# A change to a kernel

A Trainium2 kernel in raw Bass. Each change is traced through the code before it is run; then its result is given, and at the end why.

## The inputs

From the reference program:

~~~python
D_MODEL = 1024
BATCH = 1
SEQ = 128
DEPTH = 2
DEC_BATCH = 1
DEC_SEQ = 256
PAST_LEN = 128
GRID_W = 64
HEAD_DIM = 64
NA_HEADS = 4
NA_WIDTH = NA_HEADS * HEAD_DIM
NA_WIN_ROWS = 8
NA_WIN_COLS = 16
NA_QBLK_COLS = 16
NA_KBLK_COLS = NA_QBLK_COLS + NA_WIN_COLS
SC_WIDTH = 256
DA_HEADS = 4
DA_DIM = 64
DA_QK_WIDTH = 2 * DA_HEADS * DA_DIM
DA_V_WIDTH = DA_HEADS * 2 * DA_DIM
MIX_WIDTH = NA_WIDTH + SC_WIDTH + DA_V_WIDTH
IN_WIDTH = 3 * NA_WIDTH + 3 * SC_WIDTH + 2 * DA_QK_WIDTH + DA_V_WIDTH
IN_SPLITS = (NA_WIDTH, 2 * NA_WIDTH, 3 * NA_WIDTH,
             3 * NA_WIDTH + SC_WIDTH, 3 * NA_WIDTH + 2 * SC_WIDTH, 3 * NA_WIDTH + 3 * SC_WIDTH,
             3 * NA_WIDTH + 3 * SC_WIDTH + DA_QK_WIDTH, 3 * NA_WIDTH + 3 * SC_WIDTH + 2 * DA_QK_WIDTH)
QBLK = 128
ROPE_BASE = 10000.0
N_EXPERTS = 16
N_EXPERT_GROUPS = 4
EXPERTS_PER_GROUP = N_EXPERTS // N_EXPERT_GROUPS
TOP_K = 2
D_EXPERT = 256
DEEPNORM_ALPHA = (2 * DEPTH) ** 0.25
LN_EPS = 1e-5
def setup_inputs(seed: int = 0) -> dict:
    key = jax.random.key(seed)
    def nrm(i, shape, std):
        return jax.random.normal(jax.random.fold_in(key, i), shape, jnp.float32) * std
    D = D_MODEL
    return {
        "x_prompt": nrm(0, (BATCH, SEQ, D), 1.0),
        "x_sample": nrm(1, (DEC_BATCH, DEC_SEQ, D), 1.0),
        "cache_na_k": nrm(2, (DEC_BATCH, DEPTH, PAST_LEN, NA_HEADS, HEAD_DIM), 1.0),
        "cache_na_v": nrm(3, (DEC_BATCH, DEPTH, PAST_LEN, NA_HEADS, HEAD_DIM), 1.0),
        "cache_da_k": nrm(4, (DEC_BATCH, DEPTH, PAST_LEN, 2 * DA_HEADS, DA_DIM), 1.0),
        "cache_da_v": nrm(5, (DEC_BATCH, DEPTH, PAST_LEN, DA_HEADS, 2 * DA_DIM), 1.0),
        "c": nrm(6, (DEC_BATCH, D), 1.0),
        "c_ctx": nrm(7, (D,), 1.0),
        "w_mod": nrm(8, (DEPTH, D, 6 * D), 0.5 * D ** -0.5),
        "b_mod": nrm(9, (DEPTH, 6 * D), 0.02),
        "w_in": nrm(10, (DEPTH, D, IN_WIDTH), D ** -0.5),
        "na_rel_bias": nrm(11, (DEPTH, NA_HEADS, 2 * NA_WIN_ROWS - 1, 2 * NA_WIN_COLS - 1), 0.1),
        "sc_conv_w": nrm(12, (DEPTH, 3, SC_WIDTH), 3 ** -0.5),
        "sc_conv_b": nrm(13, (DEPTH, SC_WIDTH), 0.02),
        "da_lambda": nrm(14, (DEPTH, 4, DA_DIM), 0.1),
        "da_norm_g": 1.0 + nrm(15, (DEPTH, 2 * DA_DIM), 0.02),
        "w_out": nrm(16, (DEPTH, MIX_WIDTH, D), DEEPNORM_BETA * MIX_WIDTH ** -0.5),
        "ln1_g": 1.0 + nrm(17, (DEPTH, D), 0.02),
        "ln1_b": nrm(18, (DEPTH, D), 0.02),
        "w_router": nrm(19, (D, N_EXPERTS), D ** -0.5),
        "b_router": nrm(20, (N_EXPERTS,), 0.01),
        "moe_w1": nrm(21, (DEPTH, N_EXPERTS, D, D_EXPERT), D ** -0.5),
        "moe_w3": nrm(22, (DEPTH, N_EXPERTS, D, D_EXPERT), D ** -0.5),
        "moe_w2": nrm(23, (DEPTH, N_EXPERTS, D_EXPERT, D), DEEPNORM_BETA * D_EXPERT ** -0.5),
        "ln2_g": 1.0 + nrm(24, (DEPTH, D), 0.02),
        "ln2_b": nrm(25, (DEPTH, D), 0.02),
    }
def setup_inputs(seed=0):
    import zlib
    import numpy as np
    out = dict(_drawn_inputs(seed))
    spreads = {}
    factors = {'cache_na_k': 7.546,
     'cache_na_v': 6.631,
     'na_rel_bias': 64.0,
     'sc_conv_b': 30.94,
     'da_lambda': 4.216,
     'da_norm_g': 28.77,
     'b_router': 2.704}
    for name, (base, spread) in spreads.items():
        noise = np.random.default_rng([zlib.crc32(name.encode()), seed]).standard_normal(out[name].shape)
        drawn = base * np.exp(spread * noise) if base else spread * noise
        out[name] = __import__('jax').numpy.asarray(drawn.astype(out[name].dtype))
    for name, factor in factors.items():
        out[name] = (out[name] * factor).astype(out[name].dtype)
    return out
~~~

## The kernel

This version passes the check below. Parts that the changes do not touch are left out, as marked.

~~~python
from contextlib import ExitStack
import numpy as np
import concourse.bass as bass
from concourse import mybir
ALU = mybir.AluOpType
ACT = mybir.ActivationFunctionType
AX = mybir.AxisListType
F32 = mybir.dt.float32
BF16 = mybir.dt.bfloat16
U32 = mybir.dt.uint32
P = 128
D = 1024
KC = D // P
DEPTH = 2
TILES = 3
T = TILES * P
# ... lines 17 to 24 left out
HALF = 64
BLOCKS = (2 * T - E) // P + E
FEWEST = 2 * TILES
EXPERT = 6144
UP = 4096
BUFS = 4
MOST = (BLOCKS * DEPTH + 2) * 256
SCALE = DH ** -0.5
# ... lines 33 to 36 left out
RING = 8
ITEM = 2048
N_MOD = 6
W_IN0, MODS0, W_OUT0, NEXT0, ITEMS = 0, 12, 28, 32, 40
T_FIRST, T_ACTIVE, T_COUNT, T_LAST, T_NEAR, T_CODE, T_STOP, T_WHO = 0, 1, 2, 3, 4, 5, 21, 22
N_TAB = T_WHO + E
COLS = BLOCKS + 1
# ... lines 44 to 59 left out
SLOT_BANK = {"A": 0, "B": 2, "C": 4, "D": 6, "E": 7}
# ... lines 61 to 84 left out
def psum_plan():
    jobs, at = [], 0
# ... lines 87 to 93 left out
    for i, (kind, h, t) in enumerate(STEPS):
# ... lines 95 to 111 left out
    turn, plan = {s: 0 for s in SLOT_BANK}, {}
# ... lines 113 to 117 left out
def hybrid_step_kernel(nc, walls, experts_in, x_in, cond_in, cache_in, bias_in, conv_in, lam_in, lamc_in, gain_in,
# ... lines 119 to 124 left out
    with ExitStack() as ctx:
        def sb(name, shape, dt=F32):
            return ctx.enter_context(nc.sbuf_tensor(name, shape, dt))
        def sem(name):
            return ctx.enter_context(nc.semaphore(name))
# ... lines 130 to 136 left out
        attn = tail[:, 2 * TILES * D:]
        shared = sb("shared", [P, 7680])
# ... lines 139 to 144 left out
        gate_b = sb("gate_b", [P, 2, D])
        ln_b = sb("ln_b", [P, 2, D])
        wide = sb("wide", [P, 1280])
# ... lines 148 to 161 left out
        head = sb("head", [P, 2 * T])
# ... lines 163 to 168 left out
        st = sb("st", [P, 24])
# ... lines 170 to 178 left out
        rt = sb("rt", [P, 16, TILES * E])
# ... lines 180 to 186 left out
        is_half = sb("is_half", [P, COLS], U32)
        ridx = sb("ridx", [P, 2, TILES], U32)
        tab = sb("tab", [P, N_TAB])
        tabu = sb("tabu", [P, N_TAB], U32)
        from_block = sb("from_block", [P, 2], U32)
        gates = sb("gates", [P, 2, TILES])
        psum = ctx.enter_context(nc.psum_tensor("psum", [P, 8, 512], F32))
        ident = const[:, C_ID:C_ID + P]
        cos_t = const[:, C_COS:C_COS + LAT]
        sin_t = const[:, C_SIN:C_SIN + LAT]
        utri, ones, iota = constb[:, 0:P], constb[:, P:2 * P], constb[:, 2 * P:3 * P]
        xn = act_a
        h2 = shared[:, 0:3072].rearrange("p (t d) -> p t d", t=TILES)
        mix = tail[:, 0:TILES * D].rearrange("p (c t) -> p c t", c=8)
        hT = act_b.rearrange("p (k t) -> p k t", k=KC)
        kT = shared[:, 0:3072].rearrange("p (c t) -> p c t", c=6)
        qT = shared[:, 3072:7680].rearrange("p (c t) -> p c t", c=12)
        spare = v_sb[:, :, :].rearrange("p a b -> p (a b)")
        lead_eq = spare[:, 384:384 + 2 * TILES * P].rearrange("p (c s) -> p c s", c=2 * TILES)
        xg = [spare[:, 1152:2176], shared[:, 3072:4096]]
        xT = shared[:, 1024:2048]
# ... lines 208 to 215 stand in the diff
        free = {s: sem(f"free_{s}") for s in SLOT_BANK}
        dve_done, act_done, pool_done = sem("dve_done"), sem("act_done"), sem("pool_done")
        cond_in_s, const_in_s, router_in_s, layer_in_s = sem("cond_in"), sem("const_in"), sem("router_in"), sem("layer_in")
        x_in_s = [sem(f"x_in{t}") for t in range(TILES)]
# ... lines 220 to 242 left out
        gates_ready, first_gated = sem("gates_ready"), sem("first_gated")
        moe_done = sem("moe_done")
        kind_ready = sem("kind_ready")
        up_in = [sem(f"up_in{q}") for q in range(BUFS)]
        down_in = [sem(f"down_in{q}") for q in range(BUFS)]
        xg_in = [sem(f"xg_in{b}") for b in range(2)]
        gcol_ready = sem("gcol_ready")
# ... lines 250 to 256 stand in the diff
        x_out = sem("x_out")
        def bank(name, n=1):
            b = SLOT_BANK[plan[name][0]]
            return psum[:, b:b + n, :] if n > 1 else psum[:, b, :]
        def claim(eng, L, name):
            slot, turn = plan[name]
            eng.wait_ge(free[slot], L * turns[slot] + turn + 1)
        def produced(ins, name):
            ins.then_inc(full[plan[name][0]], 1)
        def await_product(eng, L, name):
            slot, turn = plan[name]
            eng.wait_ge(full[slot], L * turns[slot] + turn + 1)
        def read_out(ins, name):
            ins.then_inc(free[plan[name][0]], 1)
        def await_read(eng, L, name):
            slot, turn = plan[name]
            eng.wait_ge(free[slot], L * turns[slot] + turn + 2)
# ... lines 274 to 279 left out
        def before_last(L):
            return L.with_bounds(min_val=0, max_val=DEPTH - 2)
        def chain(eng, done):
            at = [0]
            def restart():
                at[0] = 0
                eng.sem_clear(done)
            def link(ins):
                at[0] += 1
# ... lines 289 to 294 stand in the diff
        psA, psB, psC, psD = (psum[:, 0:2, :].rearrange("p a b -> p (a b)"), psum[:, 2, :],
                              psum[:, 4:6, :].rearrange("p a b -> p (a b)"), psum[:, 6, :])
        psD_a, psD_g = (psD.rearrange("p (j v f) -> p j v f", j=2, v=2)[:, :, v, :] for v in range(2))
        passed = {e: sem(f"passed_{e}") for e in ("sp", "pe", "act", "pool")}
        def stop_here(eng, name):
            eng.sem_inc(passed[name], 1)
        block = ctx.enter_context(nc.Block())
        @block.sync
        def _(sp):
# ... lines 304 to 311 left out
            sp.dma_start(wide[:, 0:2 * P], const_in[:, N_KEPT:N_CONST]).then_inc(router_in_s, 16)
            sp.dma_start(routw[:, :, :], router_in).then_inc(router_in_s, 16)
            sp.dma_start(broute[:, :], brouter_in.partition_broadcast(P)).then_inc(router_in_s, 16)
            with sp.Fori(0, DEPTH) as L:
                sp.wait_ge(moe_done, L + 1)
# ... lines 317 to 321 left out
                def fill(L, turn):
                    for s in range(RING):
                        sp.wait_ge(ring_free, L * ITEMS + turn * RING + (s + 1))
                        sp.dma_start(ring[:, s, :], walls[(L * ITEMS + RING) + turn * RING + s]).then_inc(arrived[s], 16)
# ... lines 326 to 356 left out
                for r in range(2, E):
                    q = r % BUFS
                    e = expert(L, r)
                    if r >= BUFS:
                        used = sp.value_load(tabu[0:1, T_CODE + r - BUFS + 1:T_CODE + r - BUFS + 2],
                                             min_val=256, max_val=MOST) // 256
                        sp.wait_ge(up_full, used)
                        stop_here(sp, "sp")
                    with sp.If(active > r):
                        load_up(e, q)
                        if r >= BUFS:
                            sp.wait_ge(down_full, used)
                            stop_here(sp, "sp")
                        load_down(e, q)
                    with sp.Else():
                        if r >= BUFS:
                            sp.wait_ge(down_full, used)
                        sp.sem_inc(up_in[q], 16)
                        sp.sem_inc(down_in[q], 16)
        @block.tensor
        def _(pe):
# ... lines 378 to 406 left out
            def first_mods(items, waves):
# ... lines 408 to 411 left out
                pe.drain().then_inc(ring_free, 1)
# ... lines 413 to 421 left out
            def project(L, n, w):
# ... lines 423 to 426 left out
                if n < KEY0 and n % VALUES == 0:
                    await_read(pe, L, ("hT", part))
# ... lines 429 to 477 left out
            def attend(L, i):
                kind, h, t = STEPS[i]
                name = ("out", kind, h)
                if i == 0:
                    for n in range(KEY0 - 3, KEY0):
                        await_read(pe, L, ("proj", n))
# ... lines 484 to 500 left out
            def out_proj(L, t):
# ... lines 502 to 521 left out
                if t == 2:
                    pe.drain().then_inc(ring_free, 1)
# ... lines 524 to 534 left out
            def tokens_T(i):
                pe.wait_ge(xT_ready, i)
                def transposed(b):
# ... lines 538 to 541 left out
                    ins.then_inc(xT_full, 1)
# ... lines 543 to 574 left out
            def down_full_block(after, w):
                pe.wait_ge(hidT_ready, after)
                pe.wait_ge(yo_ready, after)
# ... lines 578 to 582 left out
                ins.then_inc(down_full, 1)
            def down_half_block(after, w):
                pe.wait_ge(hidT_ready, after)
                pe.wait_ge(yo_ready, after)
# ... lines 587 to 591 left out
                ins.then_inc(down_full, 1)
# ... lines 593 to 603 left out
            def blocks_of(L, turn, q, code, end):
# ... lines 605 to 608 left out
                with pe.Fori(0, blocks) as j:
                    i = start + j
                    with pe.If(before + j > 0):
                        hidden_T(i - 1)
                        with pe.If(full_blocks - j > 0):
                            up_full_block(i, w)
                        with pe.Else():
                            up_half_block(i, w)
                        stop_here(pe, "pe")
                    with pe.If(end - i > 1):
                        tokens_T(i + 1)
                        stop_here(pe, "pe")
                    with pe.If(j > 0):
                        pe.wait_ge(down_in[q], loads * 16 + 16)
                        down_full_block(i, w)
                    with pe.Else():
                        with pe.If(before > 0):
                            end_of(i, (q - 1) % BUFS, loads + (q > 0), before // 2)
                        stop_here(pe, "pe")
                    stop_here(pe, "pe")
# ... lines 629 to 634 stand in the diff
                        stop_here(pe, "pe")
            def finish(L, active):
                code = pe.value_load(tabu[0:1, bass.ds(active + T_CODE, 1)], min_val=0, max_val=MOST)
                after, half_block = code // 256, code % 4 // 2
                at, loads = (active + (BUFS - 1)) % BUFS, L * (E // BUFS) + (active + (BUFS - 1)) // BUFS
                hidden_T(after - 1)
                with pe.If(at > 1):
                    with pe.If(at > 2):
                        end_of(after, 3, loads, half_block)
                    with pe.Else():
                        end_of(after, 2, loads, half_block)
                    stop_here(pe, "pe")
                with pe.Else():
                    with pe.If(at > 0):
                        end_of(after, 1, loads, half_block)
                    with pe.Else():
# ... lines 651 to 656 stand in the diff
                pe.sem_inc(s, 1)
            pe.sem_inc(xT_full, 2)
            pe.wait_ge(cond_ready, 2)
            first_mods(first_item, ((0, 1, 2), (3,)))
            pe.wait_ge(const_in_s, 32)
            first_mods_T(0)
            with pe.Fori(0, DEPTH) as L:
# ... lines 664 to 669 stand in the diff
                        transposes((kind, n), KC, lambda k: xn[:, n, :].rearrange("p (a k) -> p a k", k=KC)[:, :, k])
                    elif kind == "proj":
                        project(L, n, w)
                    elif kind == "cacheT":
# ... lines 674 to 676 left out
                    elif kind == "kout":
                        for k in range(KOUT_AT - 2, KOUT_AT):
                            await_read(pe, L, ("proj", KEY0 + k))
# ... lines 680 to 684 left out
                for i, (kind, h, t) in enumerate(STEPS):
# ... lines 686 to 726 left out
                first = pe.value_load(from_block[0:1, 0:1], min_val=1, max_val=BLOCKS * DEPTH + 1)
# ... lines 728 to 730 left out
                pe.wait_ge(xT_ready, first)
# ... lines 732 to 743 left out
                lead_rows(range(KC // 2, KC)).then_inc(xT_full, 1)
                pe.wait_ge(up_in[0], L * (E // BUFS) * 16 + 16)
                await_read(pe, L, "index")
                with pe.If((rows_of_lead - 1) // HALF > 0):
                    up_full_block(first, expert_buffer(0))
                with pe.Else():
                    up_half_block(first, expert_buffer(0))
                stop_here(pe, "pe")
                pe.wait_ge(table_ready, L + 1)
                stop_here(pe, "pe")
                end = pe.value_load(tabu[0:1, T_LAST:T_LAST + 1], min_val=1, max_val=BLOCKS * DEPTH + 1)
                active = pe.value_load(tabu[0:1, T_ACTIVE:T_ACTIVE + 1], min_val=1, max_val=E)
# ... lines 756 to 762 stand in the diff
            copy = ACT.Copy
            def pre_normalise(layer, t):
                act.wait_ge(pre_rstd, 3 * layer + t + 1)
                act.activation(xn[:, t, :], x[:, t, :], ACT.Identity, scale=lnv[:, 3 + t, 1:2],
                               bias=lnv[:, 3 + t, 2:3]).then_inc(pre_xn, 1)
            def modulated(t):
                src, c = bank(("hT", t), 2).rearrange("p a b -> p (a b)"), min(t, 1)
                for k in range(KC):
                    ins = act.activation(hT[:, k, t * P:(t + 1) * P], src[:, k * P:(k + 1) * P],
                                         ACT.Identity, scale=modT[:, c, 1, k:k + 1], bias=modT[:, c, 0, k:k + 1])
                return ins
            def modulate_first(layer):
                act.wait_ge(mod1_ready, layer + 1)
                await_product(act, layer, ("hT", 0))
                read_out(modulated(0), ("hT", 0))
            def project_out(L, n):
                name = ("proj", n)
# ... lines 780 to 782 left out
                if piece in V_COL:
                    col = V_COL[piece] + 256 * piece_half
                    ins = act.activation(v_sb[:, part, col:col + 256], bank(name)[:, 0:256], copy)
                elif piece in KCH:
                    ins = act.activation(kT[:, KCH[piece] + 2 * piece_half + part, 0:T], bank(name)[:, 0:T], copy)
                else:
                    ins = act.activation(qT[:, QCH[piece] + 2 * piece_half + part, :], bank(name)[:, 0:T], copy,
                                         scale=SCALE if piece in ("daq", "naq") else 1.0)
                read_out(ins, name)
            act.dma_start(condv, cond_in).then_inc(cond_in_s, 16)
            act.wait_ge(cond_in_s, 16)
            act.activation(conds[:, 0, :, :], condv, ACT.Exp, scale=-1.0).then_inc(cond_exp, 1)
# ... lines 795 to 801 stand in the diff
            modulate_first(0)
            with act.Fori(0, DEPTH) as L:
                restart()
                for kind, *rank in projection_order():
                    n = rank[0] if rank else 0
                    if kind == "hT" and n > 0:
# ... lines 808 to 811 left out
                    elif kind == "proj":
# ... lines 813 to 911 left out
                first = act.value_load(from_block[0:1, 0:1], min_val=1, max_val=BLOCKS * DEPTH + 1)
                act.wait_ge(h2_stored, 16 * 3 * (L + 1))
                stop_here(act, "act")
                act.wait_ge(xT_full, first + 2)
                act.wait_ge(up_full, first)
                act.activation(xT, psA, copy).then_inc(xT_ready, 1)
                act.wait_ge(table_ready, L + 1)
                stop_here(act, "act")
                def tokens_out(i):
                    act.wait_ge(xT_full, i + 2)
                    act.wait_ge(up_full, i)
                    act.activation(xT, psA, copy).then_inc(xT_ready, 1)
                def gate_tanh(i):
                    act.wait_ge(up_full, i + 1)
                    act.wait_ge(hid_ready, i)
                    act.activation(silu2, psD_a, ACT.Tanh, scale=0.5).then_inc(up_tanh, 1)
                def hidden_out(i):
                    act.wait_ge(hidT_full, i + 1)
                    act.wait_ge(down_full, i)
                    act.activation(hidT, psB[:, 0:DE], copy).then_inc(hidT_ready, 1)
# ... lines 932 to 938 stand in the diff
                            for c in range(2):
                                act.dma_start(moe_d[bass.ds(j * P, HALF), 512 * c:512 * c + 512],
                                              yo[b][HALF * c:HALF * c + HALF, 0:512]).then_inc(yo_out[b], 16)
                        with act.Else():
                            act.activation(yo[b], psC, copy).then_inc(yo_ready, 1)
                            act.wait_ge(yo_ready, after + 1)
                            act.dma_start(moe_d[bass.ds(j * P, P), :], yo[b]).then_inc(yo_out[b], 16)
# ... lines 946 to 988 stand in the diff
            act.wait_ge(x_out, 48)
            act.wait_ge(state_out, 64 * DEPTH + 16)
        @block.vector
        def _(dve):
            restart, link = chain(dve, dve_done)
            tt, ts, stt = dve.tensor_tensor, dve.tensor_scalar, dve.scalar_tensor_tensor
            def norm_stats(L, n, src):
                for half_n in range(2):
                    ins = dve.bn_stats(stats[:, n % 3, half_n, :], src[:, 512 * half_n:512 * half_n + 512])
                    link(ins)
                variance(n)
            def variance(n):
                link(dve.bn_aggr(mv[:, n % 3, :], stats[:, n % 3, :, :].rearrange("p a b -> p (a b)")))
                ts(lnv[:, n % 3, 0:1], mv[:, n % 3, 1:2], EPS, None, ALU.add).then_inc(stats_ready, 1)
            def pre_stats(t, layer):
# ... lines 1004 to 1007 left out
                dve.sem_inc(pre_full, 1)
                dve.bn_aggr(mv[:, 3 + t, :], stats[:, 3 + t, :, :].rearrange("p a b -> p (a b)")).then_inc(pre_mv, 1)
            def mod_out(L, v):
# ... lines 1011 to 1014 left out
                if v == 4:
                    link(stt(mrow[:, v - 2, :], bank(name)[:, 0:256], 1.0, mrow[:, v - 2, :], ALU.add, ALU.add))
                else:
                    link(tt(mrow[:, v - 2, :], bank(name)[:, 0:256], mrow[:, v - 2, :], ALU.add))
                dve.sem_inc(free[plan[name][0]], 1)
                dve.sem_inc(mrow_ready, 1)
            link(dve.memset(tab[:, :], 1.0))
            dve.sem_inc(hid_ready, 1)
            dve.sem_inc(gained, 1)
            dve.sem_inc(silu_step, 1)
            link(dve.memset(condT[:, :, :], 0.0))
            link(dve.memset(half[:, 0:3], -0.5))
            dve.memset(half[:, 3:4], EPS).then_inc(cond_ready, 1)
            dve.wait_ge(cond_in_s, 16)
            dve.wait_ge(cond_exp, 1)
            link(ts(conds[:, 1, :, :], conds[:, 0, :, :], 1.0, None, ALU.add))
            link(dve.reciprocal(conds[:, 0, :, :], conds[:, 1, :, :]))
# ... lines 1032 to 1038 left out
            def first_mods_out(layer, b):
# ... lines 1040 to 1047 left out
                ts(modT[:, :, 1, :], modT[:, :, 1, :], 1.0, None, ALU.add).then_inc(mod1_ready, 1)
# ... lines 1049 to 1055 left out
            dve.tensor_copy(constb[:, 0:P], wide[:, 0:P]).then_inc(constb_ready, 1)
            dve.memset(constb[:, P:2 * P], 1.0).then_inc(constb_ready, 1)
            dve.tensor_copy(constb[:, 2 * P:3 * P], wide[:, P:2 * P]).then_inc(constb_ready, 1)
            dve.wait_ge(constb_ready, 3)
            with dve.Fori(0, DEPTH) as L:
# ... lines 1061 to 1063 left out
                for a in range(2):
                    dve.tensor_reduce(lams[:, a:a + 1], wide[:, 64 * a:64 * a + 64], AX.X, ALU.add).then_inc(lam_dot, 1)
                dve.wait_ge(lam_dot, 2 * L + 2)
                for c in range(ROPES):
                    await_read(dve, L, ("proj", KEY0 + c))
# ... lines 1069 to 1072 left out
                    tt(src, src, wide[:, LAT:2 * LAT], ALU.add).then_inc(roped, 1)
# ... lines 1074 to 1079 left out
                def conv(c):
# ... lines 1081 to 1087 left out
                    dve.sem_inc(mix_sc, 1)
                for n in range(CONV0, CONV1):
                    await_read(dve, L, ("proj", KEY0 + n))
# ... lines 1091 to 1105 left out
                def probabilities(i):
# ... lines 1107 to 1110 left out
                    if kind == "da":
# ... lines 1112 to 1115 left out
                        stt(p[:, 0, :], p[:, 1, :], c, p[:, 0, :], ALU.mult, ALU.add).then_inc(prob_ready, 1)
                    else:
# ... lines 1118 to 1120 left out
                        ts(p[:, 1, :], p[:, 1, :], r[:, 1:2], None, ALU.mult).then_inc(prob_ready, 1)
                def head_scale(h):
# ... lines 1123 to 1130 left out
                    dve.sem_inc(on_ready, 1)
# ... lines 1132 to 1141 left out
                def residual(t, tmp):
                    ins = stt(x[:, t, :], x[:, t, :], ALPHA, tmp, ALU.mult, ALU.add)
                    link(ins)
# ... lines 1145 to 1151 left out
                def gain_bias(t, n):
                    centred(t, n, x[:, t, :], ln_b[:, 0, :])
                    link(scaled(L, n, x[:, t, :], ln_b[:, 1, :]))
                    dve.sem_inc(gained, 1)
# ... lines 1156 to 1217 left out
                dve.tensor_copy(from_block[:, 0:1], tab[:, T_FIRST:T_FIRST + 1]).then_inc(from_ready, 1)
# ... lines 1219 to 1247 left out
                def cols(ap, n):
                    return ap.rearrange("p (e u) -> p e u", u=1).broadcast_to([P, ap.shape[1], n])
# ... lines 1250 to 1294 left out
                dve.sem_inc(sel_ready, 1)
# ... lines 1296 to 1306 left out
                dve.sem_inc(who_ready, 1)
# ... lines 1308 to 1326 left out
                link(ts(idle, num[:, 0:E], tab[:, T_ACTIVE:T_ACTIVE + 1], tab[:, T_STOP:T_STOP + 1], ALU.is_ge, ALU.mult))
                link(tt(grid(0, E, E), grid(1, E, E), rows(code, E), ALU.mult))
                link(dve.tensor_reduce(code, grid(0, E, E), AX.X, ALU.add))
                link(tt(tab[:, T_CODE:T_CODE + E], code, idle, ALU.add))
                link(tt(grid(0, E, E), grid(1, E, E), rows(halves, E), ALU.mult))
                link(dve.tensor_reduce(idle, grid(0, E, E), AX.X, ALU.add))
                link(tt(tab[:, T_CODE + 1:T_STOP + 1], tab[:, T_CODE + 1:T_STOP + 1], idle, ALU.add))
                link(dve.tensor_copy(tabu[:, 0:T_WHO], tab[:, 0:T_WHO]))
                dve.sem_inc(table_ready, 1)
                link(tt(half_at, base, blocks, ALU.add))
                link(tt(half_at, half_at, half_last, ALU.mult))
                link(tt(grid(0, COLS, E), rows(half_at, COLS), cols(num[:, 1:COLS + 1], E), ALU.is_equal))
                link(dve.memset(pair[:, 1, 0:1], 0.0))
                link(dve.tensor_reduce(pair[:, 1, 1:COLS + 1], grid(0, COLS, E), AX.X, ALU.add))
                link(stt(pair[:, 0, 0:COLS], pair[:, 1, 0:COLS], 2.0, pair[:, 1, 1:COLS + 1], ALU.mult, ALU.add))
                link(dve.tensor_copy(is_half[:, :], pair[:, 0, 0:COLS]))
# ... lines 1343 to 1363 stand in the diff
                link(tt(v16(9).rearrange("p (t e) -> p t e", t=TILES), v16(9).rearrange("p (t e) -> p t e", t=TILES),
                        st[:, 3:6].rearrange("p (t u) -> p t u", u=1).broadcast_to([P, TILES, E]), ALU.mult))
                two = pair[:, 1, 0:2 * TILES * E].rearrange("p (a n) -> p a n", a=2)
# ... lines 1367 to 1373 stand in the diff
                    combine(t)
                    gain_bias(t, 9 + t)
                    with dve.If(L < DEPTH - 1):
                        pre_stats(t, L + 1)
        @block.gpsimd
        def _(pool):
# ... lines 1380 to 1383 left out
            def pre_rstd_of(layer, t):
# ... lines 1385 to 1390 left out
                pool.sem_inc(pre_rooted, 1)
# ... lines 1392 to 1409 left out
            pool.sem_inc(gcol_ready, 1)
            with pool.Fori(0, DEPTH) as L:
# ... lines 1412 to 1416 left out
                flat = bias[:, :, :, :].rearrange("p h s c -> p (h s) c")
                pool.tensor_tensor(flat, flat, const[:, C_MASK:C_MASK + GRID_W].rearrange("p (u c) -> p u c", u=1)
                                   .broadcast_to([P, 6 * NA_HEADS, GRID_W]), ALU.add).then_inc(bias_ready, 1)
                with pool.If(L < 1):
                    pool.wait_ge(ln_in_s, 16)
                    pool.wait_ge(roped, 8)
                    for q in range(3):
                        pool.dma_start(moe_d.rearrange("(b p) d -> p b d", p=P)[:, BLOCKS // 3 * q:BLOCKS // 3 * (q + 1), :],
                                       ln_b[:, 0:1, :].broadcast_to([P, BLOCKS // 3, D])).then_inc(filled, 16)
# ... lines 1426 to 1433 left out
                pool.dma_start(gate_b[:, :, :], mod_d[:, 0, :].partition_broadcast(P)).then_inc(gate1_in, 16)
# ... lines 1435 to 1442 left out
                pool.dma_start(gate_b[:, :, :], mod_d[:, 3, :].partition_broadcast(P)).then_inc(gate2_in, 16)
# ... lines 1444 to 1446 left out
                first = pool.value_load(from_block[0:1, 0:1], min_val=1, max_val=BLOCKS * DEPTH + 1)
                def second_gather(b):
                    pool.wait_ge(xT_full, first + 1)
                    await_read(pool, L, "index")
                    stop_here(pool, "pool")
                    pool.indirect_dma_start(xg[b], None, h2_d[:, :],
                                            bass.IndirectOffsetOnAxis(gidx[:, 1:2], 0)).then_inc(xg_in[b], 16)
# ... lines 1454 to 1457 left out
                pool.sem_inc(gcol_ready, 1)
                pool.wait_ge(table_ready, L + 1)
                stop_here(pool, "pool")
                count = pool.value_load(tabu[0:1, T_COUNT:T_COUNT + 1], min_val=FEWEST, max_val=BLOCKS)
                with pool.Fori(2, count + 1) as j:
                    i = j + first
                    def gather(b):
                        pool.tensor_copy(gcol[b][:, :], gidx[:, bass.ds(j, 1)]).then_inc(gcol_ready, 1)
                        pool.wait_ge(gcol_ready, i)
                        stop_here(pool, "pool")
                        pool.indirect_dma_start(xg[b], None, h2_d[:, :],
                                                bass.IndirectOffsetOnAxis(gcol[b][:, 0:1], 0)).then_inc(xg_in[b], 16)
                    pool.wait_ge(xT_full, i)
                    with pool.If(i % 2 > 0):
                        gather(1)
                    with pool.Else():
                        gather(0)
                stop_here(pool, "pool")
                with pool.If(L < DEPTH - 1):
# ... lines 1477 to 1479 left out
                with pool.If((first + count) % 2 > 0):
                    pool.wait_ge(xg_in[1], (first + count) // 2 * 16)
                    stop_here(pool, "pool")
# ... lines 1483 to 1493 stand in the diff
                        pool.indirect_dma_start(fetched[2 * t + a], None, moe_d[:, :],
                                                bass.IndirectOffsetOnAxis(ridx[:, a, t:t + 1], 0))\
                            .then_inc(pick_in[2 * t + a], 16)
                for t in range(TILES):
                    rstd(L, 9 + t)
                    with pool.If(L < DEPTH - 1):
                        pre_rstd_of(L + 1, t)
                with pool.If(L < DEPTH - 1):
                    pool.wait_ge(moe_done, L + 2)
# ... lines 1503 to 1536 left out
def _weights(w_mod, w_in, w_out):
    walls = np.empty((DEPTH * ITEMS, P, ITEM), np.float32)
    for l in range(DEPTH):
        at = RING + l * ITEMS
        m = w_mod[l].reshape(P, KC, N_MOD, D)
        for v in range(2):
            cols = m[:, :, v].reshape(P, KC, P, 4, 2).transpose(3, 0, 1, 4, 2).reshape(4, P, ITEM)
# ... lines 1544 to 1571 left out
    ins = {
        "weights": _weights(a(w_mod), a(w_in), a(w_out)),
        "experts": _experts(a(moe_w1), a(moe_w3), a(moe_w2)),
        "x": np.concatenate([a(x_prompt)[0], a(x_sample)[0]]).reshape(TILES, P, D),
        "cond": np.stack([a(c_ctx), a(c)[0]]).reshape(2, P, KC).transpose(1, 0, 2),
        "cache": cache,
# ... lines 1578 to 1589 left out
    ins = {k: np.ascontiguousarray(v) for k, v in ins.items()}
# ... lines 1591 to 1600 left out
~~~

## The check

Each version is built for the chip and then run in the instruction-level simulator with its race detector on. The run must end, and the outputs must be finite and agree with the reference within bounds. A version can fail by a data race, a semaphore race, a deadlock, NaN or inf, wrong values, a read of memory that it has not written, or a refusal by the build. The simulator fills memory that was never written with NaN and refuses most reads of bytes that still belong to an earlier tile.

## Change 1, to the kernel above

~~~diff
--- before.py
+++ after.py
@@ -208,8 +208,13 @@
         hid = shared[:, 2048:2304]
         hidT = shared[:, 2304:2560]
         silu = shared[:, 2560:2816]
-        yo = [shared[:, 4096 + D * b:4096 + D * b + D] for b in range(3)]
-        fetched = [shared[:, 1024 * i:1024 * i + 1024] for i in range(6)]
+        yo = [shared[:, 4096:5120], shared[:, 5120:6144]]
+        near = [shared[:, 6144:7168], spare[:, 0:1024]]
+        near_eq = lead_eq.rearrange("p (b t) s -> p b t s", b=2)
+        near_p = head[:, 0:2 * TILES * P].rearrange("p (c s) -> p c s", c=2 * TILES)
+        keep = head[:, 0:2 * TILES * P].rearrange("p (c s) -> p c s", c=2 * TILES)
+        spread = wide[:, 0:2 * TILES * P].rearrange("p (c s) -> p c s", c=2 * TILES)
+        fetched = [attn[:, 2048:3072], attn[:, 3072:4096], attn[:, 4096:5120], xg[0], xg[1], shared[:, 0:1024]]
         arrived = [sem(f"arrived{s}") for s in range(RING)]
         ring_free = sem("ring_free")
         full = {s: sem(f"full_{s}") for s in SLOT_BANK}
@@ -250,7 +255,9 @@
         xT_full, xT_ready, up_full, up_tanh, hid_ready, hidT_full, hidT_ready, down_full, yo_ready = (
             sem(n) for n in ("xT_full", "xT_ready", "up_full", "up_tanh", "hid_ready", "hidT_full", "hidT_ready",
                              "down_full", "yo_ready"))
-        yo_out = [sem(f"yo_out{b}") for b in range(3)]
+        yo_out = [sem(f"yo_out{b}") for b in range(2)]
+        near_ready, near_T, near_copied = sem("near_ready"), sem("near_T"), sem("near_copied")
+        sum_full, sum_read = sem("sum_full"), sem("sum_read")
         filled = sem("filled")
         silu_step = sem("silu_step")
         pick_in = [sem(f"pick_in{i}") for i in range(6)]
@@ -289,6 +296,7 @@
                 ins.then_inc(done, 1)
                 eng.wait_ge(done, at[0])
             return restart, link
+        ps_sum = [psum[:, b:b + 2, :] for b in (2, 0, 6)]
         ps_mod1 = psum[:, 6, :].rearrange("p (v n) -> p v n", v=2)
         ps_mod1T = psum[:, 6, :].rearrange("p (v c r) -> p v c r", v=2, c=2)
         hid2, silu2 = (v.rearrange("p (j f) -> p j f", j=2) for v in (hid, silu))
@@ -629,6 +637,13 @@
             def places(L, turn, q, code, end):
                 following = expert_code(turn, q + 1) if q + 1 < BUFS else None
                 blocks_of(L, turn, q, code, end)
+                if q == 1:
+                    with pe.If(1 - turn > 0):
+                        pe.wait_ge(near_ready, L + 1)
+                        for n in range(2 * TILES):
+                            ins = pe.transpose(psum[:, 3 if n < 4 else 7, n % 4 * P:n % 4 * P + P], lead_eq[:, n, :], ident)
+                        ins.then_inc(near_T, 1)
+                        stop_here(pe, "pe")
                 if q + 1 < BUFS:
                     with pe.If(following // 4 % 4 > 0):
                         places(L, turn, q + 1, following, end)
@@ -651,6 +666,23 @@
                         end_of(after, 0, loads, half_block)
                     stop_here(pe, "pe")
                 stop_here(pe, "pe")
+                pe.drain().then_inc(moe_done, 1)
+                pe.wait_ge(near_copied, L + 1)
+                for t in range(TILES):
+                    for b in range(2):
+                        if t == 0:
+                            pe.wait_ge(yo_ready, after + b)
+                            stop_here(pe, "pe")
+                        for n in range(2):
+                            pe.matmul(ps_sum[t][:, n, :], spread[:, TILES * b + t, :], near[b][:, 512 * n:512 * n + 512],
+                                      start=(b == 0), stop=False, skip_group_check=True)
+                    for a in range(2):
+                        pe.wait_ge(pick_in[2 * t + a], 16 * L + 16)
+                        for n in range(2):
+                            ins = pe.matmul(ps_sum[t][:, n, :], keep[:, TILES * a + t, :],
+                                            fetched[2 * t + a][:, 512 * n:512 * n + 512],
+                                            start=False, stop=(a == 1), skip_group_check=True)
+                    ins.then_inc(sum_full, 1)
             for s in SLOT_BANK:
                 pe.sem_inc(free[s], 1)
             for s in (moe_done, up_full, hidT_full, down_full):
@@ -664,6 +696,8 @@
                 w = {}
                 for kind, *rank in projection_order():
                     n = rank[0] if rank else 0
+                    if kind == "hT" or rank == [1] and kind == "proj":
+                        pe.wait_ge(sum_read, 3 * L + (n + 1 if kind == "proj" else max(1, 2 * n - 1)))
                     if kind == "hT":
                         pe.wait_ge(pre_xn, 3 * L + n + 1)
                         claim(pe, L, (kind, n))
@@ -756,7 +790,6 @@
                 with pe.Fori(0, (active + (BUFS - 1)) // BUFS) as turn:
                     places(L, turn, 0, expert_code(turn, 0), end)
                 finish(L, active)
-                pe.drain().then_inc(moe_done, 1)
         @block.scalar
         def _(act):
             restart, link = chain(act, act_done)
@@ -795,7 +828,7 @@
             for s in (xT_ready, up_tanh, hidT_ready):
                 act.sem_inc(s, 1)
             act.sem_inc(yo_ready, 2)
-            for b, n in enumerate((64, 64, 32)):
+            for b, n in enumerate((64, 64)):
                 act.sem_inc(yo_out[b], n)
             act.sem_inc(state_out, 16)
             pre_normalise(0, 0)
@@ -932,7 +965,7 @@
                 def block_out(after, j):
                     def through(b):
                         act.wait_ge(down_full, after)
-                        act.wait_ge(yo_out[b], after // 3 * 32 + 32)
+                        act.wait_ge(yo_out[b], after // 2 * 32 + 32)
                         with act.If(half_block > 0):
                             act.activation(yo[b][:, 0:512], psC[:, 0:512], copy).then_inc(yo_ready, 1)
                             act.wait_ge(yo_ready, after + 1)
@@ -946,43 +979,52 @@
                             act.sem_inc(yo_out[b], 16)
                         stop_here(act, "act")
                     half_block = act.value_load(is_half[0:1, bass.ds(j, 1)], min_val=0, max_val=3) % 2
-                    with act.If(after % 3 > 1):
-                        through(2)
+                    with act.If(after % 2 > 0):
+                        through(1)
                     with act.Else():
-                        with act.If(after % 3 > 0):
-                            through(1)
-                        with act.Else():
-                            through(0)
-                        stop_here(act, "act")
+                        through(0)
+                    stop_here(act, "act")
+                def near_out(b, after, j):
+                    half_block = act.value_load(is_half[0:1, bass.ds(j, 1)], min_val=0, max_val=3) % 2
+                    act.wait_ge(down_full, after)
+                    stop_here(act, "act")
+                    with act.If(half_block > 0):
+                        act.activation(near[b][0:HALF, 0:512], psC[0:HALF, 0:512], copy)
+                        act.activation(near[b][0:HALF, 512:D], psC[HALF:P, 0:512], copy).then_inc(yo_ready, 1)
+                    with act.Else():
+                        act.activation(near[b], psC, copy).then_inc(yo_ready, 1)
                     stop_here(act, "act")
                 gate_tanh(first)
                 tokens_out(first + 1)
                 hidden_out(first)
                 gate_tanh(first + 1)
                 tokens_out(first + 2)
-                near = act.value_load(tabu[0:1, T_NEAR:T_NEAR + 1], min_val=FEWEST - 2, max_val=BLOCKS - 2)
+                early = act.value_load(tabu[0:1, T_NEAR:T_NEAR + 1], min_val=FEWEST - 2, max_val=BLOCKS - 2)
                 act.wait_ge(kind_ready, L + 1)
                 stop_here(act, "act")
-                with act.Fori(0, near - 1) as k:
+                with act.Fori(0, early - 1) as k:
                     i = first + k
                     hidden_out(i + 1)
                     block_out(i + 1, k)
                     gate_tanh(i + 2)
                     tokens_out(i + 3)
                 stop_here(act, "act")
-                hidden_out(first + near)
-                block_out(first + near, near - 1)
-                gate_tanh(first + near + 1)
-                hidden_out(first + near + 1)
-                block_out(first + near + 1, near)
-                block_out(first + near + 2, near + 1)
-                act.wait_ge(gates_ready, L + 1)
-                for t in range(TILES):
-                    act.wait_ge(pick_in[2 * t], 16 * (L + 1))
-                    act.activation(fetched[2 * t], fetched[2 * t], copy, scale=gates[:, 0, t:t + 1]).then_inc(first_gated, 1)
+                hidden_out(first + early)
+                block_out(first + early, early - 1)
+                gate_tanh(first + early + 1)
+                act.wait_ge(near_T, L + 1)
+                act.activation(wide[:, 0:512], psum[:, 3, :], copy)
+                act.activation(wide[:, 512:768], psum[:, 7, 0:256], copy).then_inc(near_copied, 1)
+                hidden_out(first + early + 1)
+                near_out(0, first + early + 1, early)
+                near_out(1, first + early + 2, early + 1)
                 with act.If(L < DEPTH - 1):
                     pre_normalise(L + 1, 0)
                     modulate_first(L + 1)
+                    for n in pick_in:
+                        act.wait_ge(n, 16 * L + 16)
+                    for b in range(2):
+                        act.sem_inc(yo_out[b], 32)
             for t in range(TILES):
                 act.wait_ge(gained, 6 * (DEPTH - 1) + 3 + t + 2)
                 act.dma_start(y_prompt if t == 0 else y_sample[(t - 1) * P:t * P, :], x[:, t, :]).then_inc(x_out, 16)
@@ -1343,21 +1385,13 @@
                 dve.sem_inc(kind_ready, 1)
                 first = dve.value_load(tabu[0:1, T_FIRST:T_FIRST + 1], min_val=1, max_val=BLOCKS * DEPTH + 1)
                 count = dve.value_load(tabu[0:1, T_COUNT:T_COUNT + 1], min_val=FEWEST, max_val=BLOCKS)
-                with dve.Fori(0, count) as j:
-                    i = j + first
+                def gated(i):
                     dve.wait_ge(up_tanh, i + 1)
                     stt(silu2, silu2, 1.0, psD_a, ALU.add, ALU.mult).then_inc(silu_step, 1)
                     dve.wait_ge(silu_step, i + 1)
                     dve.wait_ge(hidT_full, i)
                     stt(hid2, silu2, 0.5, psD_g, ALU.mult, ALU.mult).then_inc(hid_ready, 1)
-                def combine(t):
-                    a, b = fetched[2 * t], fetched[2 * t + 1]
-                    dve.wait_ge(first_gated, 3 * L + t + 1)
-                    dve.wait_ge(pick_in[2 * t + 1], 16 * (L + 1))
-                    link(stt(a, b, gates[:, 1, t:t + 1], a, ALU.mult, ALU.add))
-                    link(tt(a, a, gate_b[:, min(t, 1), :], ALU.mult))
-                    residual(t, a)
-                    norm_stats(L, 9 + t, x[:, t, :])
+                gated(first)
                 link(tt(v16(9), v16(8), v16(2), ALU.mult))
                 link(dve.tensor_reduce(st[:, 0:3], v16(9).rearrange("p (t e) -> p t e", t=TILES), AX.X, ALU.add))
                 link(dve.reciprocal(st[:, 3:6], st[:, 0:3]))
@@ -1367,7 +1401,35 @@
                 link(tt(two, rt[:, 13:15, :], rt[:, 9:10, :].broadcast_to([P, 2, TILES * E]), ALU.mult))
                 link(dve.tensor_reduce(gates[:, :, :].rearrange("p a t -> p (a t)"),
                                        pair[:, 1, 0:2 * TILES * E].rearrange("p (c e) -> p c e", e=E), AX.X, ALU.add))
-                dve.sem_inc(gates_ready, 1)
+                last_two = tab[:, T_NEAR:T_NEAR + 1]
+                at, weight, left = (rt[:, 10, 12 * n:12 * n + 12] for n in range(3))
+                flat = gates[:, :, :].rearrange("p a t -> p (a t)")
+                link(ts(at[:, 0:6], st[:, 14:20], last_two, None, ALU.is_equal))
+                link(ts(at[:, 6:12], st[:, 14:20], 1.0, last_two, ALU.subtract, ALU.is_equal))
+                for b in range(2):
+                    ins = tt(weight[:, 6 * b:6 * b + 6], at[:, 6 * b:6 * b + 6], flat, ALU.mult)
+                link(ins)
+                link(tt(left[:, 0:6], at[:, 0:6], at[:, 6:12], ALU.add))
+                link(ts(left[:, 0:6], left[:, 0:6], -1.0, 1.0, ALU.mult, ALU.add))
+                link(tt(left[:, 0:6], left[:, 0:6], flat, ALU.mult))
+                for b in range(2):
+                    link(tt(near_p, cols(st[:, 8:14], P), iota.rearrange("p (u s) -> p u s", u=1).broadcast_to([P, 6, P]),
+                            ALU.is_equal))
+                    link(tt(near_p, near_p, cols(weight[:, 6 * b:6 * b + 6], P), ALU.mult))
+                    link(tt(near_eq[:, b, :, :], near_p[:, 0:TILES, :], near_p[:, TILES:2 * TILES, :], ALU.add))
+                for c in range(2 * TILES):
+                    ins = ts(keep[:, c, :], ident, left[:, c:c + 1], None, ALU.mult)
+                link(ins)
+                dve.sem_inc(near_ready, 1)
+                with dve.Fori(1, count) as j:
+                    gated(j + first)
+                def combine(t):
+                    a = fetched[2 * t]
+                    dve.wait_ge(sum_full, 3 * L + t + 1)
+                    tt(a, ps_sum[t].rearrange("p a b -> p (a b)"), gate_b[:, min(t, 1), :], ALU.mult).then_inc(sum_read, 1)
+                    dve.wait_ge(sum_read, 3 * L + t + 4)
+                    residual(t, a)
+                    norm_stats(L, 9 + t, x[:, t, :])
                 dve.wait_ge(gate2_in, 16 * (L + 1))
                 dve.wait_ge(ln_in_s, (2 * L + 2) * 16)
                 for t in range(TILES):
@@ -1483,11 +1545,12 @@
                 with pool.Else():
                     pool.wait_ge(xg_in[0], (first + count) // 2 * 16)
                     stop_here(pool, "pool")
-                pool.wait_ge(yo_out[0], (first + count) // 3 * 32 + 64)
+                early = pool.value_load(tabu[0:1, T_NEAR:T_NEAR + 1], min_val=FEWEST - 2, max_val=BLOCKS - 2)
+                pool.wait_ge(xT_full, first + count + 1)
                 stop_here(pool, "pool")
-                pool.wait_ge(yo_out[1], (first + count + 2) // 3 * 32 + 32)
+                pool.wait_ge(yo_out[0], (first + early) // 2 * 32 + 64)
                 stop_here(pool, "pool")
-                pool.wait_ge(yo_out[2], (first + count + 1) // 3 * 32 + 32)
+                pool.wait_ge(yo_out[1], (first + early + 1) // 2 * 32 + 32)
                 stop_here(pool, "pool")
                 for t in range(TILES):
                     for a in range(2):
~~~

### Trace

1. Hunks in the diff's order.
 - Buffers: `yo` goes from three to two. `near` is `shared[:, 6144:7168]` and `spare[:, 0:1024]`. `near_eq` aliases `lead_eq`. `near_p` and `keep` alias `head`, and `spread` is `wide[:, 0:768]`. `fetched` moves to `attn[:, 2048:5120]`, `xg[0]`, `xg[1]` and `shared[:, 0:1024]`.
 - Semaphores: `yo_out` becomes two. New ones are `near_ready`, `near_T`, `near_copied`, `sum_full`, `sum_read`.
 - `ps_sum` covers bank pairs 2-3, 0-1 and 6-7.
 - PE: six transposes into banks 3 and 7 at `q == 1`, turn 0. `finish` gets the earlier `moe_done` increment and the sum matmuls. The projection loop gets waits on `sum_read`. The old drain goes.
 - ACT: initial `yo_out` is (64, 64), parity is by 2, `near_out` is new, `near_T` is copied to `wide`, and gating of `fetched` goes.
 - DVE: `gated(first)` is peeled, weights and `keep` are built, and `combine` reads PSUM.
 - Pool: waits before the gathers are rewritten.

2. Does `yo_out` count correctly with two buffers? Take layer 0 with `first = 1`, count 6, so `early = 4`. `block_out` runs with `after` 2, 3, 4, 5.
 - after=2 uses b=0 and waits 2//2*32+32 = 64, met by the initial 64. after=3 uses b=1 and waits 64. after=4 waits 96, met by the 32 from after=2. after=5 waits 96 on b=1.
 - Both end at 128. Pool waits (1+4)//2*32+64 = 128 and (1+4+1)//2*32+32 = 128.
 - The two blocks that skip DRAM are covered by `act.sem_inc(yo_out[b], 32)`, one per parity. ACT issues these only after its `pick_in` waits, which follow Pool's waits, so they cannot satisfy the latter early.

3. `yo_ready` starts at 2. `near_out(0, first+early+1)` brings it to `first+early+2`, which is first+count and equals `after` in `finish`. `near_out(1, ...)` brings it to after+1. The sum matmuls wait `yo_ready, after + b`, so each `near[b]` is complete before use.

4. Is there an overlap between `near[1]` (spare 0 to 1024) and `near_eq` (spare 384 to 1152)? ACT writes `near[1]` after `act.wait_ge(near_T, L + 1)`, and `near_T` is incremented by the last transpose that reads `lead_eq`. The skill on TensorE says matmuls complete in program order, so one increment covers all six.
 The earlier reading of `lead_eq` by `lead_rows` precedes `up_full`, then `up_tanh`, then `gated(first)` on DVE. That orders the overwrite.

5. PSUM banks.
 - Transposes use bank 3 columns 0:512 and bank 7 columns 0:256. ACT copies exactly those, and PE waits `near_copied` before writing 2-3.
 - Bank 2's last read is `hidden_out`, ahead of the last down matmul through `hidT_ready`. Banks 0-1 were last read by `tokens_out`, ahead of the last up matmul. Bank 6 was last read by `gated`, whose `hid_ready` precedes `hidden_T`.
 Within a layer the bank order holds.

6. Pool's `xT_full, first + count + 1`: the lead block reaches `first + 2`, and each later `tokens_T` adds one. With six blocks that makes first+7, which is first+count+1. The transposes reading `xg` are therefore over before the gathers overwrite `xg`.

7. Does `near_ready` hang PE? DVE reaches it after `gated(first)`, which needs `up_tanh` and `hidT_full` for the first block only. PE has issued that up block before the places loop. No cycle comes from there.

8. Now `sum_read`. Its creation is `sum_full, sum_read = sem("sum_full"), sem("sum_read")`. The name is new in this diff, so an unchanged line left out cannot name it. Every mention in the diff is:
 - increment: `tt(a, ps_sum[t]..., gate_b...).then_inc(sum_read, 1)` in `combine`, three per layer, six in all;
 - wait on PE: `pe.wait_ge(sum_read, 3 * L + (n + 1 if kind == "proj" else max(1, 2 * n - 1)))`;
 - wait on DVE: `dve.wait_ge(sum_read, 3 * L + t + 4)`.

9. Values on PE at L=0: hT 0 waits for max(1, -1) = 1, hT 1 for 1, hT 2 for 3, and proj 1 for 2. Values on DVE at L=0: after its own increments 1, 2, 3 it waits for 4, 5, 6. At L=1 it waits for 7, 8, 9. Both sets suppose an initial value of 3.

10. Does something supply that 3? The printed starting increments are PE's `for s in (moe_done, up_full, hidT_full, down_full)` and `xT_full`; ACT's `(xT_ready, up_tanh, hidT_ready)`, `yo_ready`, `yo_out`, `state_out`; DVE's `hid_ready`, `gained`, `silu_step`; and Pool's `gcol_ready`. None is `sum_read`, and none of those lines was extended in the diff. The free-slot loop runs over `SLOT_BANK` only. The semaphore therefore starts at 0.

11. Follow PE at L=0. The loop over `projection_order()` reaches an `hT` entry, and the wait sits before `pre_xn` and `claim`. It needs 1.
 The first increment is in layer 0's `combine(0)`, behind `dve.wait_ge(sum_full, 1)`. `sum_full` comes from PE in `finish`, after the whole of layer 0. PE waits for DVE, and DVE waits for PE.
 ACT's `modulate_first(0)` waits for PE's product `("hT", 0)`, so it stops too.

12. As a second test, suppose PE got past its wait. DVE in `combine(0)` would have 1 and need 4, while only DVE raises the semaphore, so it would block itself. Six increments can never reach 9 in any case.

13. Remaining places, briefly. Stale upper rows of a half block in `near` meet zero rows of `spread`. The lines that load into `wide` or `attn` after the earlier `moe_done` are left out, so that ordering stays open. It would matter only after layer 0's experts, which PE never reaches.

14. Weighing: the buffer, bank and `yo_out` bookkeeping holds where it is printed. The missing starting value of `sum_read` is certain on every schedule and is met at the first transposes of layer 0, ahead of any possible race in the sums. The forecast is a hang, with PE waiting for `sum_read` to reach 1.

Verdict before the run: it deadlocks (chance of passing: 3 in 100).

### Result

The version deadlocked.

~~~text
DeadlockException: Deadlock detected!
simulate(): machine quiescent with 17 timeline(s) still parked — deadlock:
  core 0 I-3247: parked on SemWait { wait: SyncWait { sync_type: semaphore, id: 110, ant_name: Some("full_B"), wait_mode: sem_ge_imm, wait_value: Some(1), wait_reg: None }, receive_overhead_ns: 8 }
  core 0 I-4221: parked on SemWait { wait: SyncWait { sync_type: semaphore, id: 115, ant_name: Some("free_B"), wait_mode: sem_ge_reg, wait_value: None, wait_reg: Some("DVE_tmp_4218") }, receive_overhead_ns: 7 }
[cut]
~~~

## Trying a fix

Steps 10 and 11 name the fault: `sum_read` lacks its starting 3. I-3247 waits for `full_B` 1, likely the `("hT", 0)` product; I-4221 waits for `free_B` downstream. The cut message shows no `sum_read` line. DVE, the only incrementer, should supply 3, satisfying step 12 too.

~~~diff
--- before.py
+++ after.py
@@ -1065,4 +1065,5 @@
             dve.sem_inc(gained, 1)
             dve.sem_inc(silu_step, 1)
+            dve.sem_inc(sum_read, 3)
             link(dve.memset(condT[:, :, :], 0.0))
             link(dve.memset(half[:, 0:3], -0.5))
~~~

With 3 at the start, layer 0's PE waits for 1, 2 and 3 pass, and each `combine` reaches exactly its own 4 to 9. Layer 1's PE waits for 4, 5 and 6 then count layer 0's reads. All increments come from DVE in order, so no new semaphore race is expected. The remaining risk is a race the hang hid, in left-out loads after the earlier `moe_done` or in the reused buffers. Chance of passing: 86 in 100.

The patched version passed the check.

The run confirms that a starting 3 for `sum_read` ends the deadlock; the patched version was not run on a chip. The patch cures the fault and gives up no part of the change: layer 1's waits still need real reads. By the printed waits the increment could as well stand beside `pe.sem_inc(xT_full, 2)` (not run). That I-4221's wait lies "downstream" is a reading of left-out lines. The race that the forecast feared did not show.

## Why change 1 failed

The rule comes from the code: a wait for at least a count needs enough increments to reach that count, none of which depends on the wait. Before the change `combine` read SBUF, so in the printed lines the transposes waited only for `pre_xn` and in `claim`, whose slots get their start from `pe.sem_inc(free[s], 1)`. The sums use PSUM outside that plan, and their new semaphore got no such start. A chip would hang too (not run), since no schedule raises the count.

The trace in hindsight. Steps 8 to 11 decided it: all increments and waits of the new name were listed, the missing 3 was derived, and the cycle through `sum_full` was followed. Step 12's second test holds too.

Step 4's ordering of `lead_rows` and step 13's zero rows of `spread` rest partly on left-out lines. The deadlock tests none of the later bookkeeping. The patched version, which differs by one line, shows that steps 2 to 7 and step 13's open doubt about the earlier `moe_done` raise no failure in the simulator. That settles nothing about the chip.

To carry over. When a change adds a semaphore whose waits carry an offset above the increments made so far, list its starting increment and recount the first trip of each waiting engine, especially where the wait stands ahead of the work that leads to the first increment.
